# A change to a kernel

A Trainium2 kernel in Tile. Each change is traced through the code before it is run; then its result is given, and at the end why.

## The inputs

From the reference program:

~~~python
D_MODEL = 1024
BATCH = 1
SEQ = 1024
DEPTH = 2
CHUNK = 64
Q_BLOCK = 128
N_MIXERS = 2
N_HEADS = 16
HEAD_DIM = 64
D_ATT = N_HEADS * HEAD_DIM
SSM_GROUP = 16
D_SSM = D_MODEL
N_GROUPS = D_SSM // SSM_GROUP
STATE = 64
_FF_RAW = -(-8 * D_MODEL // 3)
D_FF = -(-_FF_RAW // 256) * 256
N_FOX = (DEPTH + 1) // 2
N_S5 = DEPTH // 2
EPS = 1e-6
DT_MIN = 1e-3
DT_MAX = 1e-1
kernel_name = 'hybrid_fox_s5_sandwich_trunk'
~~~

The reference program's inputs, by name, type and shape:

~~~text
x: float32 [1, 1024, 1024]
fox_w_in: float32 [1, 1024, 4112]
fox_b_f: float32 [1, 16]
fox_q_gain: float32 [1, 64]
fox_k_gain: float32 [1, 64]
fox_w_out: float32 [1, 1024, 1024]
s5_w_in: float32 [1, 1024, 1024]
s5_log_dt: float32 [1, 64]
s5_lam_re: float32 [1, 64, 64]
s5_lam_im: float32 [1, 64, 64]
s5_b_re: float32 [1, 64, 64, 16]
s5_b_im: float32 [1, 64, 64, 16]
s5_c_re: float32 [1, 64, 16, 64]
s5_c_im: float32 [1, 64, 16, 64]
s5_d: float32 [1, 1024]
s5_w_glu: float32 [1, 1024, 1024]
s5_w_out: float32 [1, 1024, 1024]
mix_pre_gain: float32 [2, 1024]
mix_post_gain: float32 [2, 1024]
ffn_pre_gain: float32 [2, 1024]
ffn_post_gain: float32 [2, 1024]
ffn_w_gate: float32 [2, 1024, 2816]
ffn_w_up: float32 [2, 1024, 2816]
ffn_w_down: float32 [2, 2816, 1024]
~~~

## The kernel

This version passes the check below. Parts that the changes do not touch are left out, as marked.

~~~python
import math
from contextlib import ExitStack
import concourse.bass as bass
import concourse.tile as tile
from concourse import mybir
from concourse.masks import make_identity
from concourse._compat import with_exitstack
F32 = mybir.dt.float32
F32R = mybir.dt.float32r
AF = mybir.ActivationFunctionType
ALU = mybir.AluOpType
P = 128
D = 1024
NT = 8
NH = 16
HD = 64
FF = 2816
NF = FF // P
EPS = 1e-6
NEG = -1e30
NPG = 35
LNEXP = 'natural_log_exp_and_others'
MAGIC = 1.5 * 2.0 ** 23
PROJ = (0, 1)
GP = 0
AX = 1.0
PTB = (2,)
PVB = (3,)
def f32(ap):
    return ap.bitcast(F32)
class Rings:
    def __init__(self, tc, pool, n):
        self.pool, self.n, self.uid, self.r = pool, n, 0, {}
    def set(self, **rings):
        for k, v in rings.items():
            self.r[k] = [list(v), 0]
    def __call__(self, ring, shape=(P, D), dt=F32):
        r = self.r[ring]
        pg = r[0][r[1] % len(r[0])]
        r[1] += 1
        self.uid += 1
        return self.pool.tile(list(shape), dt, tag=f"p{pg}", name=f"{ring}_{self.uid}")
def weave(*streams):
    st = [[g, 0.0, max(t, 1e-6)] for g, t in streams]
    while st:
        s = min(st, key=lambda e: e[1] / e[2])
        try:
            s[1] += next(s[0])
        except StopIteration:
            st.remove(s)
def run(g):
    for _ in g:
        pass
def chain(*gs):
    for g in gs:
        yield from g
class Trunk:
    def __init__(self, ctx, tc, A, out):
        self.tc, self.nc, self.A, self.out = tc, tc.nc, A, out
        nc = self.nc
        mk = lambda name, bufs, **k: ctx.enter_context(tc.tile_pool(name=name, bufs=bufs, **k))
        self.cst = mk("cst", 1)
        self.hp = mk("hp", 4)
        self.pp = mk("pp", 1)
        self.sm = mk("sm", 4)
        self.psS = mk("psS", 2, space=bass.MemoryType.PSUM)
        self.psb = mk("psb", 1, space=bass.MemoryType.PSUM)
        self.dr = mk("dr", 1, space=bass.MemoryType.DRAM)
        self.uid = 0
        self.R = Rings(tc, self.pp, NPG)
        self.R.set(raw=[0, 1, 2], wh=[3, 4], wl=[5, 6])
        self.B = {}
        c = self.cst
        self.ident = c.tile([P, P], F32, name="ident")
        make_identity(nc, self.ident)
        self.eps = c.tile([P, 1], F32, name="eps")
        nc.vector.memset(self.eps, EPS)
        self.one = c.tile([P, 1], F32, name="one")
        nc.vector.memset(self.one, 1.0)
        self.lsub, self.proj = nc.vector, PROJ
        self.W, self.loaded, self.cut, self.taken, self.done = [], [], [], 0, {None}
    def nm(self, s):
        self.uid += 1
        return f"{s}{self.uid}"
    def S(self, name, shape=(P, D)):
        return self.psS.tile(list(shape), F32, tag="S", name=self.nm(name))
    def pb(self, ring, shape=(P, 512)):
        r = self.B.setdefault(ring, [0])
        bank = ring[r[0] % len(ring)]
        r[0] += 1
        return self.psb.tile(list(shape), F32, tag=f"b{bank}", name=self.nm(f"b{bank}_"))
    def small(self, name, shape=(P, 1)):
        return self.sm.tile(list(shape), F32, tag=name, name=self.nm(name))
    def dram(self, name, shape):
        return self.dr.tile(list(shape), F32, tag=name, name=name)
    def bcast(self, v, n, parts=P):
        return bass.AP(tensor=v.tensor, offset=v.offset, ap=[[0, parts], [1, n]])
    def plan(self, *items):
        self.W += items
    def _load(self, i):
        if i < len(self.W) and i == len(self.loaded) and self.W[i][3] in self.done:
            src, shape = self.W[i][:2]
            raw = self.R("raw", shape)
            self.nc.sync.dma_start(raw, src)
            self.loaded.append(raw)
    def _cut(self, i):
        if i < len(self.W) and i == len(self.cut) and self.W[i][4] in self.done:
            self._load(i)
            src, shape, rings = self.W[i][:3]
            raw = self.loaded[i]
            if callable(rings):
                self.cut.append(rings(raw))
            else:
                h, l = self.R(rings[0], shape, F32R), self.R(rings[1], shape, F32R)
                self.split(h, l, raw)
                self.cut.append((h, l))
            self._load(i + 1)
            self._load(i + 2)
    def split(self, h, l, src):
        self.nc.scalar.copy(h, src)
        self.lsub.tensor_sub(l, src, f32(h))
    def take(self, ahead=1):
        i = self.taken
        self.taken += 1
        for j in range(i, i + 1 + ahead):
            self._cut(j)
        return self.cut[i]
    def cols(self, W, col):
        return (W[:, col:col + P].rearrange("(k p) n -> p k n", p=P), (P, 8, P), ("wh", "wl"), None, None)
    def rows(self, W, row, rings):
        return (W[row:row + P, :], (P, D), rings, None, None)
    def mm3(self, ps, lh, ll, rh, rl, start, stop):
        mm = self.nc.tensor.matmul
        mm(ps, lh, rh, start=start, stop=False)
        mm(ps, lh, rl, start=False, stop=False)
        mm(ps, ll, rh, start=False, stop=stop)
    def fm(self, ps, w, hT, half):
        wh, wl = w
        h, l = hT[half]
        for k in range(8):
            self.mm3(ps, wh[:, k, :], wl[:, k, :], h[:, k, :], l[:, k, :], k == 0, k == 7)
            if k % 4 == 3:
                yield 2.6
    def new_hT(self):
        return [tuple(self.hp.tile([P, 8, 512], F32R, tag="H", name=self.nm("hT")) for _ in range(2))
                for _ in range(2)]
    def rstd(self, src, junk, cuts=1, out=None):
        nc = self.nc
        V = nc.vector
        ss, n = self.small("ss"), D // cuts
        for i in range(cuts):
            s = slice(i * n, i * n + n)
            part = self.small("sp") if i else ss
            nc.scalar.activation(junk[:, s], src[:, s], AF.Square, accum_out=part)
            if i:
                V.tensor_add(ss, ss, part)
        rt = self.small("rt")
        self.sqrt = nc.scalar.activation(rt, ss, AF.Sqrt, bias=self.eps, scale=1.0 / D)
        v, t, rr = self.small("vv"), self.small("tt"), self.small("rr") if out is None else out
        V.tensor_scalar(v, ss, -0.5 / D, -0.5 * EPS, op0=ALU.mult, op1=ALU.add)
        V.reciprocal(rr, rt)
        V.scalar_tensor_tensor(t, rr, v, rr, op0=ALU.mult, op1=ALU.mult)
        V.scalar_tensor_tensor(rr, t, 1.5, rr, op0=ALU.add, op1=ALU.mult)
        return rr
    def norm(self, src, gain, out, pool=False):
        nc = self.nc
        rr = self.rstd(src, out)
        if pool:
            nc.gpsimd.tensor_mul(out, src, gain)
            self.poolop = nc.gpsimd.tensor_scalar(out, out, rr, 1.0, op0=ALU.mult, op1=ALU.mult)
        else:
            nc.vector.scalar_tensor_tensor(out, src, rr, gain, op0=ALU.mult, op1=ALU.mult)
    def to_fm(self, xn, hl, banks):
        nc = self.nc
        for k0 in (0, 4):
            ps = self.pb(banks, (P, 4, P))
            for k in range(4):
                nc.tensor.transpose(ps[:, k, :], xn[:, (k0 + k) * P:(k0 + k + 1) * P], self.ident)
            h, l = hl(k0)
            nc.scalar.copy(h, ps)
            nc.vector.tensor_sub(l, ps, f32(h))
    def hT_dst(self, hT, tb):
        h, l = hT[tb // 4]
        c = (tb % 4) * P
        return lambda k0: (h[:, k0:k0 + 4, c:c + P], l[:, k0:k0 + 4, c:c + P])
    def gain(self, ring, v):
        g = self.R(ring)
        self.nc.sync.dma_start(g, self.bcast(v, D))
        return g
    def fox_setup(self):
        nc, A, c = self.nc, self.A, self.cst
        self.bones = c.tile([P, P], F32R, name="bones")
        nc.vector.memset(f32(self.bones), 0.0)
        for i in range(2):
            nc.vector.memset(f32(self.bones[i * 64:i * 64 + 64, i * 64:i * 64 + 64]), 1.0)
        self.cmask = c.tile([P, P], F32, name="cmask")
        nc.gpsimd.memset(self.cmask, 0.0)
        nc.gpsimd.affine_select(out=self.cmask, in_=self.cmask, compare_op=ALU.is_ge, fill=NEG, base=0,
                                pattern=[[-1, P]], channel_multiplier=1)
        self.gcol = []
        for nm_, s in (("fox_q_gain", HD ** -0.5), ("fox_k_gain", 1.0)):
            t = c.tile([P, 1], F32, name=nm_ + "c")
            v = A[nm_]
            for i in range(2):
                nc.sync.dma_start(t[i * 64:i * 64 + 64, :],
                                  bass.AP(tensor=v.tensor, offset=v.offset, ap=[[1, HD], [1, 1]]))
            nc.vector.tensor_scalar_mul(t, t, -0.5 * s)
            self.gcol.append(t)
        self.bf = c.tile([NH, 1], F32, name="bf")
        v = A["fox_b_f"]
        nc.sync.dma_start(self.bf, bass.AP(tensor=v.tensor, offset=v.offset, ap=[[1, NH], [1, 1]]))
        self.wf = self.R("wf", (P, 8, 48), F32R)
        raw = self.R("wr", (P, 8, NH))
        nc.sync.dma_start(raw, A["fox_w_in"][0][:, 4 * D:4 * D + NH].rearrange("(k p) n -> p k n", p=P))
        nc.gpsimd.memset(f32(self.wf[:, :, NH:32]), 0.0)
        nc.gpsimd.tensor_copy(self.wf[:, :, 0:NH], raw)
        nc.gpsimd.tensor_sub(self.wf[:, :, 32:48], raw, f32(self.wf[:, :, 0:NH]))
        self.negc = self.dram("negc", [NH, D])
    def forget_logits(self, hT):
        nc, R = self.nc, self.R
        wfs = self.wf
        z, t1, ones = (R("fg", (NH, D)) for _ in range(3))
        nc.gpsimd.memset(ones, 1.0)
        for hf in range(2):
            ps = self.pb(self.proj)
            h, l = hT[hf]
            for k in range(8):
                if k == 7:
                    for k2 in range(8):
                        nc.tensor.matmul(ps[0:NH], wfs[:, k2, 0:NH], l[:, k2, :], start=False, stop=False)
                nc.tensor.matmul(ps[0:48], wfs[:, k, 0:48], h[:, k, :], start=(k == 0), stop=(k == 7))
            s = slice(hf * 512, hf * 512 + 512)
            nc.scalar.copy(t1[:, s], ps[32:48])
# ... lines 234 to 236 left out
    def forget_sum(self):
        nc = self.nc
        z, t1, ones = self.fgt
        nc.scalar.activation(t1, z, AF.Abs)
        nc.scalar.activation(t1, t1, AF.Exp, scale=-1.0)
        nc.scalar.activation(t1, t1, AF.Ln, bias=self.one[0:NH])
        nc.vector.tensor_scalar_mul(z, z, -1.0)
        nc.vector.scalar_tensor_tensor(t1, z, 0.0, t1, op0=ALU.max, op1=ALU.add)
        nc.vector.tensor_tensor_scan(z, ones, t1, 0.0, op0=ALU.mult, op1=ALU.add)
        nc.sync.dma_start(self.negc, z)
    def qk_proj(self, w, hT, hf, st):
        nc = self.nc
        if "p" not in st:
            st["p"] = [self.R(f"p{i}", dt=F32R) for i in st["pages"]]
        ps = self.pb(self.proj)
        yield from self.fm(ps, w, hT, hf)
        X, Y = st[hf] = self.R("pt", (P, 2, 512)), self.R("pt", (P, 2, 512), F32R)
        nc.scalar.activation(X[:, 0], ps, AF.Square)
        nc.vector.tensor_copy(X[:, 1], ps)
        nc.scalar.copy(Y[:, 0], X[:, 0])
        nc.vector.tensor_sub(Y[:, 1], X[:, 0], f32(Y[:, 0]))
    def qk_norm(self, which, hf, st):
        nc = self.nc
        X, Y = st[hf]
        p2 = self.pb(self.proj)
        nc.tensor.matmul(p2, self.bones, Y[:, 0], start=True, stop=False)
        nc.tensor.matmul(p2, self.bones, Y[:, 1], start=False, stop=True)
        t, qs, r = X[:, 0], X[:, 1], f32(Y[:, 0])
        nc.scalar.activation(Y[:, 0], p2, AF.Ln, bias=self.eps, scale=1.0 / HD)
# ... lines 266 to 281 left out
    def v_proj(self, w, hT, res, between):
# ... lines 283 to 286 left out
        def tr(hf):
            p2 = self.pb(self.proj, (P, 4, 2, HD))
            for i in range(4):
                tb = hf * 4 + i
                nc.tensor.transpose(p2[:, i].rearrange("p a b -> p (a b)"), vf[:, tb * P:tb * P + P], self.ident)
            nc.scalar.copy(vt[hf][:, :, :, 0:HD], p2)
            nc.vector.tensor_sub(vt[hf][:, :, :, HD:P], p2, f32(vt[hf][:, :, :, 0:HD]))
        for hf in range(2):
            ps = self.pb(self.proj)
            yield from self.fm(ps, w, hT, hf)
            nc.scalar.copy(vf[:, hf * 512:hf * 512 + 512], ps)
            if hf:
                tr(0)
                yield 0.5
            else:
                yield from between
        tr(1)
        yield 0.5
    def qkv(self, hT, res, hp):
        v = []
        q = dict(pages=[9, 11] if hp == 0 else self.qkp[0])
        k = dict(pages=[7, 8, 10] if hp == 0 else self.qkp[1])
        self.qkp = [q["pages"][0], k["pages"][0]], ([12, 13, 14] if hp == 0 else self.qkp[2]), [q["pages"][1]] + k["pages"][1:]
        if hp == 0:
            self.lsub = self.nc.gpsimd
            with self.tc.issue_after(self.poolop.ins):
                wq, wk = self.take(), self.take(0)
            self.lsub = self.nc.vector
            yield from self.qk_proj(wq, hT, 0, q)
# ... lines 316 to 318 left out
            self.proj = (0, 1, 2, 3)
            with self.tc.issue_after(self.sqrt.ins):
                self.nc.scalar.preload_act_table_set(LNEXP)
            self.forget_sum()
            yield from self.qk_norm(0, 0, q)
            yield from self.qk_proj(wk, hT, 1, k)
            wv = self.take()
            yield from self.qk_norm(1, 0, k)
            yield from self.qk_norm(0, 1, q)
        else:
            wk = self.take()
            yield from self.qk_proj(wk, hT, 0, k)
            yield from self.qk_proj(wk, hT, 1, k)
            wq = self.take()
            yield from self.qk_norm(1, 0, k)
            yield from self.qk_proj(wq, hT, 0, q)
            yield from self.qk_norm(1, 1, k)
            yield from self.qk_proj(wq, hT, 1, q)
            wv = self.take()
            yield from self.qk_norm(0, 0, q)
        last = self.qk_norm(0, 1, q) if hp else self.qk_norm(1, 1, k)
        yield from self.v_proj(wv, hT, v, last)
        res.update(q=q["p"], k=k["p"], v=v)
    def gate(self, hp, o, hT, og_d):
        nc = self.nc
        w = self.take()
        sg = self.R("pt")
        og = self.R("pt" if hp < 7 else "ogk", (P, 8, P))
        for hf in range(2):
            ps = self.pb(self.proj)
            yield from self.fm(ps, w, hT, hf)
            nc.scalar.copy(sg[:, hf * 512:hf * 512 + 512], ps)
        a = nc.scalar.activation(sg, sg, AF.Sigmoid)
        with self.tc.issue_after(a.ins):
            b = nc.scalar.preload_act_table_set(LNEXP)
        nc.vector.tensor_mul(og, o[hp].rearrange("p (a b) -> p b a", b=8), sg.rearrange("p (a b) -> p b a", b=8))
        if hp < 7:
            nc.sync.dma_start(og_d[hp * P:hp * P + P, :], og.rearrange("p a b -> p (a b)"))
        else:
            self.lastk = og
        self.done.add(f"og{hp}" if hp < 7 else "og")
    def attend(self, c, o):
        nc = self.nc
        units = [(h, qb) for h in range(NH) for qb in range(8)]
        An, pt, Pt, pv = {}, {}, {}, {}
        def load_bias(h):
            An[h] = self.R("An")
            nc.sync.dma_start(An[h], self.bcast(self.negc[h:h + 1, :], D))
        def scores(h, qb):
# ... lines 368 to 372 left out
            for c0 in range(0, nk, 512):
                c1 = min(c0 + 512, nk)
                nc.tensor.matmul(ps[:, c0:c1], q[:, qs], k[:, c0:c1], start=True, stop=False)
                nc.tensor.matmul(ps[:, c0:c1], q[r, qs], kl[r, c0:c1], start=False, stop=True)
            nc.vector.tensor_add(ps[:, qs], ps[:, qs], self.cmask)
            m, nm = self.small("mx"), self.small("nm")
# ... lines 379 to 386 left out
        def transposes(h, qb):
# ... lines 388 to 392 left out
            for g in range(0, qb + 1, 4):
                n = min(4, qb + 1 - g)
                p2 = self.pb(PTB, (P, 4, P))
                for i in range(n):
                    nc.tensor.transpose(p2[:, i], p[:, (g + i) * P:(g + i + 1) * P], self.ident)
                th, tl = pt[h, j][g // 4]
                dh, dl = th[:, 0:n, qq * P:qq * P + P], tl[:, 0:n, qq * P:qq * P + P]
                nc.scalar.copy(dh, p2[:, 0:n])
                nc.vector.tensor_sub(dl, p2[:, 0:n], f32(dh))
        def values(h, j):
# ... lines 403 to 406 left out
            if j % 2 == 0:
                pv[h] = self.pb(PVB)
            out = pv[h][:, (j % 2) * 256:(j % 2) * 256 + 256]
            last = 2 * j + 1
            seq = [(0, 0)] + [(kb, i) for kb in range(1, last + 1) for i in (0, 1)] + [(0, 1)]
            t = pt.pop((h, j))
            for n_, (kb, i) in enumerate(seq):
                lo = P if kb == last else 0
                nc.tensor.matmul(out[:, lo:], vt[kb // 4][:, kb % 4, h2, :], t[kb // 4][i][:, kb % 4, lo:],
                                 start=(n_ == 0), stop=(n_ == len(seq) - 1))
            if j % 2:
# ... lines 418 to 439 left out
    def fox(self, hT, og_d, begin, outr):
        c = [{} for _ in range(8)]
        o = [None] * 8
        weave((self.qkv(hT, c[0], 0), 11.0), (begin, 4.0))
        self.proj = PROJ
        self.R.set(pt=list(range(25, 29)))
        att = self.attend(c, o)
        held = [next(att)]
        def until(hp):
            while held and held[0][1] <= hp:
                yield held[0][0]
                held.clear()
                for x in att:
                    held.append(x)
                    break
        for hp in range(8):
            if hp == 7:
                a, f, b = self.qkp
                pages = f + [15, 16, 29, 33] + a + b + [17, 18, 19, 20]
                self.R.set(woh=pages[0::2], wol=pages[1::2], **outr)
            fill = [self.pre_out(4)] if hp == 7 else [self.qkv(hT, c[hp + 1], hp + 1)]
            if hp:
                fill.insert(GP, self.gate(hp - 1, o, hT, og_d))
            weave((until(hp), 28.5 * AX), (chain(*fill), 34.0 * (hp < 7) + 10.4 * (hp > 0)))
        run(self.gate(7, o, hT, og_d))
    def pre_out(self, n):
        self.wo_pre = []
        for _ in range(n):
            self.wo_pre.append(self.take())
            yield 2.0
    def out_proj(self, xload, gpost, gpre, x_d):
        nc, R = self.nc, self.R
        ws = self.wo_pre
        act = self.take()
        while len(ws) < 8:
            ws.append(self.take())
        hT = self.new_hT()
        g1, g2 = self.gain("gn", gpost), self.gain("gn", gpre)
        def after(tb, ps):
            x, y = R("x"), R("y")
            nc.sync.dma_start(x, xload(tb))
            self.norm(ps, g1, y)
            nc.vector.tensor_add(x, x, y)
            nc.sync.dma_start(x_d[:, tb, :], x)
            y = R("y")
            self.norm(x, g2, y)
            return y
        pend = []
        for tb in range(8):
            sh, sl = act if tb == 0 else self.take()
            ps = self.S("pso")
            for k in range(8):
# ... lines 492 to 500 left out
    def ffn_plan(self, i, sizes, extra=()):
        A = self.A
# ... lines 503 to 508 left out
        for fs in parts + [()]:
            for f in fs[:1]:
                self.plan(self.cols(Wg, f * P), self.cols(Wu, f * P))
            for f in prev:
                self.plan(self.rows(Wd, f * P, ("wdh", "wdl")))
            if not fs:
                self.plan(*extra)
            for f in fs[1:]:
# ... lines 517 to 519 left out
    def ffn(self, parts, hT, finish, beside=iter(()), extra=0):
        nc, R = self.nc, self.R
        m = [None] * 8
        def gu(f):
            wg = self.take()
            wu = self.take()
            pg, pu = self.S("pg"), self.S("pu")
            s = R("s")
            gh, gl = R("gh", dt=F32R), R("gl", dt=F32R)
            for hf in range(2):
                c = slice(hf * 512, hf * 512 + 512)
                run(self.fm(pg[:, c], wg, hT, hf))
                with self.tc.issue_after(self.sqrt.ins):
                    nc.scalar.activation(s[:, c], pg[:, c], AF.Silu)
                run(self.fm(pu[:, c], wu, hT, hf))
                nc.vector.tensor_mul(s[:, c], s[:, c], pu[:, c])
                nc.scalar.copy(gh[:, c], s[:, c])
                nc.vector.tensor_sub(gl[:, c], s[:, c], f32(gh[:, c]))
            return gh, gl
        def down(fs, g, pi):
            w = [self.take() for f in fs]
            n = len(fs)
            for tb in range(8):
# ... lines 543 to 545 left out
                for nh in range(2):
                    c = slice(nh * 512, nh * 512 + 512)
                    ps = self.pb((0, 1, 2, 3))
                    for j in range(n):
                        self.mm3(ps, g[j][0][:, t], g[j][1][:, t], w[j][0][:, c], w[j][1][:, c], j == 0, j == n - 1)
                    if pi == 0:
                        nc.scalar.copy(m[tb][:, c], ps)
                    else:
                        nc.vector.tensor_add(m[tb][:, c], m[tb][:, c], ps)
                if pi == len(parts) - 1:
                    finish(tb, m[tb])
                    if tb < extra:
                        self.take()
        prev = None
        for pi, fs in enumerate(parts):
            g = [gu(fs[0])]
            if prev is not None:
                down(*prev)
            next(beside, None)
            for f in fs[1:]:
                g.append(gu(f))
                next(beside, None)
            prev = (fs, g, pi)
        down(*prev)
    def exp(self, x, out, tmp):
        V = self.nc.vector
# ... lines 572 to 587 left out
    def s5_small(self):
        nc, A, c, R = self.nc, self.A, self.cst, self.R
        V = nc.vector
# ... lines 591 to 593 left out
        def tmp2():
            cnt[0] += 1
            return rw[:, cnt[0] - 1, 0:2]
        for i, k in enumerate(("s5_lam_re", "s5_lam_im")):
            nc.sync.dma_start(rw[:, i], A[k][0].rearrange("(a b) p -> a (b p)", b=2))
        dt = rw[:, 4, 64:66]
        nc.sync.dma_start(dt, A["s5_log_dt"][0].rearrange("(a b) -> a b", b=2))
        self.exp(dt, dt, tmp2)
        dtb = dt[:, :, None].to_broadcast([32, 2, HD])
        for i in range(2):
            V.tensor_mul(rw[:, 2 + i].rearrange("a (b p) -> a b p", b=2), rw[:, i].rearrange("a (b p) -> a b p", b=2), dtb)
        ps = self.pb((0, 1, 2, 3), (P, 4, 32))
        for i in range(4):
            nc.tensor.transpose(ps[:, i], rw[:, i], self.ident[0:32, 0:32])
        w = R("s5t1", (P, 32, 32))
        used = [0]
        def tmp():
            used[0] += 1
            return w[:, used[0] - 1]
        L = [tmp() for _ in range(4)]
# ... lines 614 to 621 left out
        m8 = self.m8 = c.tile([P, 32], F32, name="m8")
# ... lines 623 to 625 left out
        hpi = c.tile([P, 1], F32, name="hpi")
        V.memset(hpi, math.pi / 2)
        ang, n, r, sn, cs = (w[:, 8 + 3 * i:11 + 3 * i] for i in range(5))
        used[0] = 23
        for i, k in enumerate((1.0, 8.0, 128.0)):
            V.tensor_scalar_mul(ang[:, i], th, k)
        C1 = 6.28125
# ... lines 633 to 647 left out
        v = A["mix_pre_gain"][1]
        nc.sync.dma_start(self.g5, bass.AP(tensor=v.tensor, offset=v.offset, ap=[[1, P], [P, 8]]))
        R2 = R2[:, 0:512].rearrange("p (i n a) -> p i n a", i=2, n=8)
        for X in (pw, R1, R2):
# ... lines 652 to 659 left out
        def powers(X, top):
            n = 1
            while n < top:
                c_ = min(n, top - n)
                self.cmul(X[:, 0, n + 1:n + 1 + c_], X[:, 1, n + 1:n + 1 + c_], X[:, 0, 1:1 + c_], X[:, 1, 1:1 + c_],
                          X[:, 0, n:n + 1].to_broadcast([P, c_, 32]), X[:, 1, n:n + 1].to_broadcast([P, c_, 32]),
                          kk[:, 0, :c_], kk[:, 1, :c_])
                n += c_
# ... lines 668 to 670 left out
        z = self.z = c.tile([P, 2, 32], F32, name="z5")
# ... lines 672 to 684 left out
    def cmul(self, ore, oim, xr, xi, yr, yi, k1, k2):
        tt = self.nc.vector.tensor_tensor
        tt(k1, xr, yr, op=ALU.mult)
        tt(k2, xi, yi, op=ALU.mult)
        tt(ore, k1, k2, op=ALU.subtract)
        tt(k1, xr, yi, op=ALU.mult)
        tt(k2, xi, yr, op=ALU.mult)
        tt(oim, k1, k2, op=ALU.add)
    def s5_params(self):
        nc, A, R = self.nc, self.A, self.R
        for _ in range(4):
# ... lines 696 to 698 left out
        braw, kk = R("s5w0", (P, 2, 32, 16)), R("s5w1", (P, 2, 32, 16))
        for i, k in enumerate(("s5_b_re", "s5_b_im")):
            nc.sync.dma_start(braw[:, i], A[k][0].rearrange("(a b) p c -> (b p) a c", b=2))
        nc.vector.tensor_scalar_mul(braw[:, 1], braw[:, 1], -1.0)
        self.bb = R("bb", (P, 2, 32, 16))
        zr, zi = (self.z[:, i, :, None].to_broadcast([P, 32, 16]) for i in range(2))
        self.cmul(self.bb[:, 0], self.bb[:, 1], braw[:, 0], braw[:, 1], zr, zi, kk[:, 0], kk[:, 1])
        yield
        craw = [R(f"s5w{i}", (P, 8, 2, HD)) for i in range(2)]
        for i, k in enumerate(("s5_c_re", "s5_c_im")):
            for d in range(2):
                nc.sync.dma_start(craw[i][:, :, d], A[k][0].rearrange("(t g) c p -> (g c) t p", g=8))
        self.cc = R("cc", (P, 2, 32, 16))
        for i in range(2):
            ps = self.S("psC", (P, 8, P))
            for t in range(8):
                nc.tensor.transpose(ps[:, t], craw[i][:, t].rearrange("p d s -> p (d s)"), self.ident)
            for d in range(2):
                r = slice(d * 64, d * 64 + 64)
# ... lines 718 to 722 left out
        def finish(ch, bp):
            ps = self.S("psT", (P, 4, 2, P))
            for q in range(4):
                for i in range(2):
                    nc.tensor.transpose(ps[:, q, i], bp[:, i, q].rearrange("p j c -> p (j c)"), self.ident)
            T = R("s5w1", (P, D))
            nc.scalar.copy(T, ps.rearrange("p a b c -> p (a b c)"))
            nc.sync.dma_start(self.T_d[ch], T)
        bp = None
        for ch in range(8):
            if ch:
# ... lines 734 to 736 left out
            def e1(i):
                return self.R1[:, i, :, pr].rearrange("p n a -> p a n")[:, :, None, :].to_broadcast(sh)
            def e2(i):
                return self.R2[:, i, :, pr].rearrange("p n a -> p a n")[:, :, :, None].to_broadcast(sh)
            self.prod(G, rot[:, 0], e1(0), e2(0), e1(1), e2(1), ALU.subtract, k[:, 0])
            self.prod(G, rot[:, 1], e1(0), e2(1), e1(1), e2(0), ALU.add, k[:, 1])
# ... lines 743 to 750 left out
    def pwr(self, i, o, pr):
        return self.pw[:, i, o:o + 8, pr].rearrange("p n a -> p a n")[:, :, :, None].to_broadcast((P, 4, 8, 16))
    def coef(self, X, i, pr):
        return X[:, i, pr, None, :].to_broadcast((P, 4, 8, 16))
    def prod(self, eng, out, x1, y1, x2, y2, op, k):
        eng.tensor_tensor(out, x1, y1, op=ALU.mult)
        eng.tensor_tensor(k, x2, y2, op=ALU.mult)
        eng.tensor_tensor(out, out, k, op=op)
    def s5_tables(self, ch):
        nc, R = self.nc, self.R
        V, G = nc.vector, nc.gpsimd
# ... lines 762 to 764 left out
        nc.sync.dma_start(T.rearrange("p a b c -> p (a b c)"), self.T_d[ch])
        half = [slice(i * 64, i * 64 + 64) for i in range(2)]
        cp, kg = R("cp", (P, 4, 2, 8, 16)), R("kg", (P, 2, 4, 8, 16))
        for i, op in enumerate((ALU.add, ALU.subtract)):
            G.tensor_tensor(kg[:, 0], self.coef(self.cc, i, pr), self.pwr(0, 0, pr), op=ALU.mult)
            G.tensor_tensor(kg[:, 1], self.coef(self.cc, 1 - i, pr), self.pwr(1, 0, pr), op=ALU.mult)
            for gi in range(2):
                nc.scalar.copy(self.bs[half[i], :, gi], self.bb[half[gi], i, pr])
                G.tensor_tensor(cp[half[i], :, gi], kg[half[gi], 0], kg[half[gi], 1], op=op)
        cp = cp.rearrange("p q g t c -> p q g (t c)")
        self.tab[ch] = cp, T, rot
        yield 0.1
        dd = self.cst.tile([16, 8, 16], F32, tag="dd", name=self.nm("dd"))
        v = self.A["s5_d"][0]
        nc.sync.dma_start(dd.rearrange("p a b -> p (a b)"),
                          bass.AP(tensor=v.tensor, offset=v.offset + ch * P, ap=[[0, 16], [1, P]]))
        G.tensor_mul(dd, dd, self.ident[0:16, None, 0:16].to_broadcast([16, 8, 16]))
        KT = R("bp", (16, 4, 2, P))
        for gi in range(2):
            pk = self.pb((2, 3), (P, 4, P))
            for q in range(4):
                nc.tensor.matmul(pk[0:16, q], self.bs[:, q, gi], cp[:, q, gi], start=True, stop=True)
            nc.scalar.copy(KT[:, :, gi], pk[0:16])
        yield 1.7
        KT = KT.rearrange("p q g n -> p (q g) n")
        G.tensor_add(KT[:, :, 0:16], KT[:, :, 0:16], dd)
        if ch < 2:
            self.M.append(R("M", (P, 8, P)))
            G.memset(self.M[ch], 0.0)
        M = self.M[ch % 2]
        for j in range(8):
            s = 7 - j
            nc.sync.dma_start(M[j * 16:j * 16 + 16, :, s * 16:], KT[:, :, 0:P - s * 16])
        yield 0.1
    def s5_states(self, ch):
        nc, R = self.nc, self.R
        V = nc.vector
        cp, T, rot = self.tab[ch]
        cs, sn = rot[:, 0], rot[:, 1]
        ps = self.S("psu", (P, 8, P))
        for g in range(8):
            nc.tensor.transpose(ps[:, g], self.U[ch][:, g].rearrange("p j c -> p (j c)"), self.ident)
        u = R("u", (P, 8, P))
        nc.scalar.copy(u, ps)
        yield 0.9
        E = [self.pb((0, 1), (P, 4, P)) for _ in range(2)]
        for q in range(4):
            for gi in range(2):
                r = slice(gi * 64, gi * 64 + 64)
                for i in range(2):
                    nc.tensor.matmul(E[i][r, q], T[:, q, i, r], u[:, 2 * q + gi], start=True, stop=True)
        yield 3.4
        Z, k = R("Z", (P, 2, 4, P)), R("k", (P, 2, 4, P))
        V.tensor_mul(Z[:, 0], cs, E[0])
        V.tensor_mul(k[:, 0], sn, E[1])
        V.tensor_mul(Z[:, 1], cs, E[1])
        V.tensor_mul(k[:, 1], sn, E[0])
        V.tensor_add(Z[:, 0], Z[:, 0], k[:, 0])
        V.tensor_sub(Z[:, 1], Z[:, 1], k[:, 1])
        yield 0.1
        for i in range(2):
            for q in range(4):
                V.tensor_tensor_scan(k[:, i, q], self.m8[:, 4 * ch + q:4 * ch + q + 1].to_broadcast([P, P]), Z[:, i, q],
                                     0.0, op0=ALU.mult, op1=ALU.add)
        yield 0.1
        S = R("S5", (P, 4, 2, P))
        V.memset(S[:, :, :, 0:1], 0.0)
        a, b_ = slice(0, P - 1), slice(1, P)
        for i, op in enumerate((ALU.subtract, ALU.add)):
            V.tensor_mul(Z[:, 0, :, a], cs[:, :, a], k[:, i, :, a])
            V.tensor_mul(Z[:, 1, :, a], sn[:, :, a], k[:, 1 - i, :, a])
            for gi in range(2):
                r, r2 = slice(i * 64, i * 64 + 64), slice(gi * 64, gi * 64 + 64)
                V.tensor_tensor(S[r, :, gi, b_], Z[r2, 0, :, a], Z[r2, 1, :, a], op=op)
        self.st[ch] = u, S
        yield 0.1
    def s5_out(self, ch, yT):
        nc, R = self.nc, self.R
        cp, M = self.tab[ch][0], self.M[ch % 2]
        u, S = self.st[ch]
        Y = R("Y", (P, 8, P))
        for gi in range(2):
            py = self.pb((2, 3), (P, 4, P))
            for q in range(4):
                nc.tensor.matmul(py[:, q], u[:, 2 * q + gi], M[:, 2 * q + gi], start=True, stop=False)
                nc.tensor.matmul(py[:, q], S[:, q, gi], cp[:, q, gi], start=False, stop=True)
            nc.scalar.activation(Y.rearrange("p t (q g c) -> p g q t c", g=2, c=16)[:, gi],
                                 py.rearrange("p q (t c) -> p q t c", c=16), AF.Gelu_apprx_tanh)
            yield 2.6
        yield 0.1
        ps = self.S("psY", (P, 8, P))
        for t in range(8):
            nc.tensor.transpose(ps[:, t], Y[:, t], self.ident)
        for hf in range(2):
            h, l = yT[hf]
            src = ps[:, hf * 4:hf * 4 + 4].rearrange("p a b -> p (a b)")
            nc.scalar.copy(h[:, ch], src)
            nc.vector.tensor_sub(l[:, ch], src, f32(h[:, ch]))
        yield 0.9
    def s5_w_in_cut(self, k):
        def cut(raw):
            if k == 0:
                self.wi5 = self.new_hT()
            for hf in range(2):
                h, l = self.wi5[hf]
                s = raw[:, hf * 512:hf * 512 + 512]
                self.nc.scalar.copy(h[:, k], s)
                self.nc.gpsimd.tensor_sub(l[:, k], s, f32(h[:, k]))
        return cut
    def s5_in(self, tb, x, rr):
        nc = self.nc
        h, l = self.R("ih", (P, 8, P), F32R), self.R("il", (P, 8, P), F32R)
        for k0 in (0, 4):
            ps = self.pb((0, 1, 2, 3), (P, 4, P))
            for k in range(4):
                nc.tensor.transpose(ps[:, k], x[:, (k0 + k) * P:(k0 + k + 1) * P], self.ident)
            for k in range(4):
                g = self.g5[:, k0 + k:k0 + k + 1]
                nc.scalar.activation(h[:, k0 + k], ps[:, k], AF.Copy, scale=g)
            for k in range(4):
                g = self.g5[:, k0 + k:k0 + k + 1]
                nc.vector.scalar_tensor_tensor(l[:, k0 + k], ps[:, k], g, f32(h[:, k0 + k]), op0=ALU.mult,
                                               op1=ALU.subtract)
        pu = self.S("psU", (P, 2, 512))
        for hf in range(2):
            wh, wl = self.wi5[hf]
            for k in range(8):
                self.mm3(pu[:, hf], h[:, k], l[:, k], wh[:, k], wl[:, k], k == 0, k == 7)
            for c in range(4):
                u, p = self.U[4 * hf + c][:, :, 7 - tb], pu[:, hf, c * P:c * P + P].rearrange("p (g c) -> p g c", c=16)
                if c % 2:
                    nc.scalar.activation(u, p, AF.Copy, scale=rr)
                else:
                    nc.vector.tensor_scalar_mul(u, p, rr)
    def s5_mix(self):
        yT = self.new_hT()
        st = {0: self.s5_states(0), 1: self.s5_states(1)}
        ts = {ch: self.s5_tables(ch) for ch in range(2, 8)}
        def step(d, ch, n=1):
            for _ in range(n):
                if ch in d:
                    next(d[ch], None)
        step(ts, 2)
        step(st, 0, 8)
        step(st, 1, 2)
        for ch in range(8):
            if ch == 2:
                self.R.set(bp=[11, 32])
            out = self.s5_out(ch, yT)
            step(st, ch + 1)
            next(out)
            next(out)
            step(st, ch + 1)
            step(ts, ch + 2)
            step(ts, ch + 3)
            if ch + 2 < 8:
                st[ch + 2] = self.s5_states(ch + 2)
                step(st, ch + 2)
            if ch == 6:
                self.glu_start(yT)
            step(st, ch + 1)
            next(out, None)
            next(out, None)
            step(st, ch + 2)
            step(ts, ch + 2)
        return yT
    def glu_start(self, yT):
        self.R.set(wh=[4, 3], wl=[6, 5])
        w = self.take()
        self.glu0 = [(ps, self.fm(ps, w, yT, hf)) for hf, ps in enumerate((self.pb((0, 1)), self.pb((0, 1))))]
        for ps, g in self.glu0:
            next(g)
    def glu(self, yT, gs_d):
        nc, R = self.nc, self.R
        self.wo_pre = []
        for f in range(8):
            w = self.take() if f else None
            gt = R("gt" if f < 7 else "gtk")
            if f >= 1:
                self.wo_pre.append(self.take())
            for hf in range(2):
                s = slice(hf * 512, hf * 512 + 512)
                ps, g = (self.pb((0, 1, 2, 3)), None) if f else self.glu0[hf]
                run(g or self.fm(ps, w, yT, hf))
                sg = R("sg5", (P, 512))
                nc.scalar.activation(sg, ps, AF.Sigmoid)
                h, l = yT[hf]
                nc.vector.tensor_add(gt[:, s], f32(h[:, f]), f32(l[:, f]))
                nc.vector.tensor_mul(gt[:, s], gt[:, s], sg)
            if f < 7:
                nc.sync.dma_start(gs_d[f * P:f * P + P, :], gt)
                if f == 6:
                    self.done.add("gs6")
            else:
                self.lastk = gt.rearrange("p (a b) -> p a b", b=P)
        self.done.add("gs")
@with_exitstack
def trunk(ctx: ExitStack, tc: tile.TileContext, A, out):
    T = Trunk(ctx, tc, A, out)
    nc, R = T.nc, T.R
    rg = lambda a, b: list(range(a, b))
    Wi = A["fox_w_in"][0]
    og_d = T.dram("og_d", [D, D])
    gs_d = T.dram("gs_d", [D, D])
    x1_d, x2_d, x3_d = (T.dram(f"x{i}_d", [P, 8, D]) for i in (1, 2, 3))
    def wo(W, k):
        return T.rows(W, k * P, ("woh", "wol"))
    def act_plan(src, name):
        def cut(tb):
            def f(raw):
                h, l = R("wh", (P, 8, P), F32R), R("wl", (P, 8, P), F32R)
                T.split(h[:, 0:7], l[:, 0:7], raw)
                T.split(h[:, 7], l[:, 7], T.lastk[:, tb])
                return h, l
            return f
        return [(src[0:7 * P, tb * P:tb * P + P].rearrange("(k p) n -> p k n", p=P), (P, 7, P), cut(tb), name + "6",
                  name) for tb in range(8)]
    for hp in range(8):
        if hp == 0:
            T.plan(*(T.cols(Wi, j * D) for j in range(3)))
        it = [[T.cols(Wi, j * D + (hp + 1) * P) for j in (1, 0, 2)]] if hp < 7 else []
        if hp:
            it.insert(GP, [T.cols(Wi, 3 * D + (hp - 1) * P)])
        for x in it:
            T.plan(*x)
    act = act_plan(og_d, "og")
    wos = [wo(A["fox_w_out"][0], k) for k in range(8)]
    T.plan(*wos[:4], T.cols(Wi, 3 * D + 7 * P), act[0], *wos[4:], *act[1:])
    parts0 = T.ffn_plan(0, [2] * 11,
                        [T.rows(A["s5_w_in"][0], k * P, T.s5_w_in_cut(k)) for k in range(8)])
    for f in range(8):
        T.plan(T.cols(A["s5_w_glu"][0], f * P))
        if f >= 1:
            T.plan(wo(A["s5_w_out"][0], f - 1))
    act = act_plan(gs_d, "gs")
    T.plan(act[0], wo(A["s5_w_out"][0], 7), *act[1:])
    parts1 = T.ffn_plan(1, [2] * 9 + [4])
    OUTR = dict(woh=rg(7, 15), wol=rg(15, 23), x=[23, 24], y=[25, 26, 27], gn=[28, 29, 30])
    FFNR = dict(gh=rg(7, 10), gl=rg(10, 13), wdh=rg(13, 16), wdl=rg(16, 19), m=rg(19, 27), s=[27, 28])
    OUT0 = dict(x=[23, 24], y=[25, 26, 27],
                gn=[21, 22], ogk=[32])
    R.set(**FFNR)
    R.set(pw=[29], R1=[30], R2=[31], s5t0=[34], s5t1=[32], s5t2=[33], s5w0=[28], s5w1=[32], fx=[32, 4], fj=[28, 6], ih=[7, 10], il=[13, 16],
          U=[8, 9, 11, 12, 14, 15, 17, 18], bb=[34], cc=[33], kg=[28],
          cp=[21, 7, 2], T=[22, 13], M=[23, 16], rot=[24, 10], bp=[32], u=[25, 8], Z=[19], k=[20], S5=[26, 9], Y=[27],
          gt=[31, 32], sg5=[33], gtk=[34])
    R.set(**{f"p{i}": [i] for i in range(7, 15)}, vt=rg(15, 19), pth=rg(19, 22), ptl=rg(22, 25), pt=rg(25, 29) + [23, 24], An=[29, 30], Pt=[31, 32],
          o=[33, 34], x=[15, 16, 17, 18, 22, 13], y=[30, 12, 14], gn=[33], wf=[34], wr=[32], fg=[19, 20, 21])
    x0 = A["x"][0]
    hT = T.new_hT()
    g0 = []
    def first_norm(tbs, banks):
        for tb in tbs:
            T.norm(xs[tb], g0[0], ys[tb], tb % 2 == 1)
            T.to_fm(ys[tb], T.hT_dst(hT, tb), banks)
            yield 1.0
    xs, ys = {}, {}
    for tb in range(8):
        xs[tb], ys[tb] = R("x"), R("y")
        nc.sync.dma_start(xs[tb], x0[tb * P:tb * P + P, :])
        if tb == 0:
            g0.append(T.gain("gn", A["mix_pre_gain"][0]))
        if tb == 3:
            T._load(0)
            T._load(1)
    T.fox_setup()
    run(first_norm(range(0, 4), (0, 1, 2, 3)))
    T.fox(hT, og_d, first_norm(range(4, 8), (2, 3)), OUT0)
    xr = x0.rearrange("(p b) d -> p b d", b=8)
    hT = T.out_proj(lambda tb: xr[:, tb, :], A["mix_post_gain"][0], A["ffn_pre_gain"][0], x1_d)
# ... lines 1035 to 1038 left out
    def fin0(tb, m):
        if not gp:
            gp.append(T.gain("s", A["ffn_post_gain"][0]))
            R.set(wh=[3], wl=[5])
        x = R("fx")
        nc.sync.dma_start(x, x1_d[:, tb, :])
        rr = T.rstd(m, R("fj"))
        nc.vector.scalar_tensor_tensor(m, m, rr, gp[0], op0=ALU.mult, op1=ALU.mult)
        nc.vector.tensor_add(m, x, m)
        nc.sync.dma_start(x2_d[:, tb, :], m)
        ys.append((m, T.rstd(m, R("fj"), out=T.rr5[:, tb:tb + 1])))
# ... lines 1050 to 1054 left out
    for tb in range(8):
        T.s5_in(tb, *ys[tb])
        if tb in (5, 7):
            run(T.s5_tables(int(tb == 7 and 5 < 7)))
    yT = T.s5_mix()
    R.set(raw=[0, 1, 2], **OUTR)
    T.glu(yT, gs_d)
    hT = T.out_proj(lambda tb: x2_d[:, tb, :], A["mix_post_gain"][1], A["ffn_pre_gain"][1], x3_d)
    R.set(**FFNR)
    R.set(gh=[7, 8, 9, 29], gl=[10, 11, 12, 30], wdh=[13, 14, 15, 31], wdl=[16, 17, 18, 32])
    gp1 = []
    def fin1(tb, m):
        if not gp1:
            R.set(x=[3, 4], y=[5, 6], j=[0, 1])
            gp1.append(T.gain("s", A["ffn_post_gain"][1]))
        x, y = R("x"), R("y")
        nc.sync.dma_start(x, x3_d[:, tb, :])
        cuts = 2 if tb == 7 else 1
        n = D // cuts
        for i in range(0, D, n):
            (nc.gpsimd if tb < 6 else nc.vector).tensor_mul(y[:, i:i + n], m[:, i:i + n], gp1[0][:, i:i + n])
        rr = T.rstd(m, R("j"), cuts)
        for i in range(0, D, n):
# ... lines 1078 to 1081 left out
_INS = ['x', 'fox_w_in', 'fox_b_f', 'fox_q_gain', 'fox_k_gain', 'fox_w_out', 's5_w_in', 's5_log_dt', 's5_lam_re',
        's5_lam_im', 's5_b_re', 's5_b_im', 's5_c_re', 's5_c_im', 's5_d', 's5_w_glu', 's5_w_out', 'mix_pre_gain',
        'mix_post_gain', 'ffn_pre_gain', 'ffn_post_gain', 'ffn_w_gate', 'ffn_w_up', 'ffn_w_down']
_OUTS = [((1, 1024, 1024), 'float32')]
def kernel(**inputs):
# ... lines 1087 to 1093 left out
    for name in _INS:
        a = _np.ascontiguousarray(inputs[name])
        arrays[f"in_{name}_dram"] = a
        args[name] = nc.dram_tensor(f"in_{name}_dram", a.shape, _mybir.dt.from_np(a.dtype), kind="ExternalInput").ap()
    outs = []
    for i, (shape, dtype) in enumerate(_OUTS):
        dt = _mybir.dt.from_np(_np.dtype(dtype))
        outs.append(nc.dram_tensor(f"out_{i}_dram", shape, dt, kind="ExternalOutput").ap())
    with _tile.TileContext(nc) as tc:
        trunk(tc, args, outs[0])
    r = _run(nc, [arrays], core_ids=[0])
    return r.results[0]["out_0_dram"]
~~~

## The check

Each version is built for the chip and then run in the instruction-level simulator with its race detector on. The run must end, and the outputs must be finite and agree with the reference within bounds. A version can fail by a data race, a semaphore race, a deadlock, NaN or inf, wrong values, a read of memory that it has not written, or a refusal by the build. The simulator fills memory that was never written with NaN and refuses most reads of bytes that still belong to an earlier tile. Tile gives a tile its slot at its first write; tiles of one tag take their slots in the order in which the code first writes them, while other ready work may be reordered; a deadlock over slots is found when the kernel is built. The race detector takes semaphore waits and drains, with what follows from them, as order. Queue order serves between TensorE's matmuls and transposes, except in the row-tile case below; on another engine it does not order a compute instruction's write after an earlier compute instruction's read, whatever the distance. It also counts as data races, when nothing orders them, two engines on one PSUM bank and 32-partition quadrant, reads included; two matmuls from different row tiles of one tiling mode into one bank and quadrant; and two Pool instructions in which different Q7 cores both read or both write the same 16 partitions, the cores being counted from each operand's start partition. A wait on an engine's compute instruction covers its earlier compute instructions. Most reads of SBUF or PSUM bytes last written under another tensor's name are refused, padding included.

## Change 1, to the kernel above

~~~diff
--- before.py
+++ after.py
@@ -134,13 +134,13 @@
         mm(ps, lh, rh, start=start, stop=False)
         mm(ps, lh, rl, start=False, stop=False)
         mm(ps, ll, rh, start=False, stop=stop)
-    def fm(self, ps, w, hT, half):
+    def fm(self, ps, w, hT, half, step=4):
         wh, wl = w
         h, l = hT[half]
         for k in range(8):
             self.mm3(ps, wh[:, k, :], wl[:, k, :], h[:, k, :], l[:, k, :], k == 0, k == 7)
-            if k % 4 == 3:
-                yield 2.6
+            if k % step == step - 1:
+                yield 0.65 * step
     def new_hT(self):
         return [tuple(self.hp.tile([P, 8, 512], F32R, tag="H", name=self.nm("hT")) for _ in range(2))
                 for _ in range(2)]
@@ -854,7 +854,7 @@
         yield 0.1
         ps = self.S("psY", (P, 8, P))
         for t in range(8):
-            nc.tensor.transpose(ps[:, t], Y[:, t], self.ident)
+            self.ytr = nc.tensor.transpose(ps[:, t], Y[:, t], self.ident)
         for hf in range(2):
             h, l = yT[hf]
             src = ps[:, hf * 4:hf * 4 + 4].rearrange("p a b -> p (a b)")
@@ -912,6 +912,9 @@
                 self.R.set(bp=[11, 32])
             out = self.s5_out(ch, yT)
             step(st, ch + 1)
+            if ch == 7:
+                with self.tc.issue_after(self.ytr.ins):
+                    next(gl)
             next(out)
             next(out)
             step(st, ch + 1)
@@ -921,7 +924,8 @@
                 st[ch + 2] = self.s5_states(ch + 2)
                 step(st, ch + 2)
             if ch == 6:
-                self.glu_start(yT)
+                gl = self.glu_start(yT)
+                next(gl)
             step(st, ch + 1)
             next(out, None)
             next(out, None)
@@ -930,21 +934,31 @@
         return yT
     def glu_start(self, yT):
         self.R.set(wh=[4, 3], wl=[6, 5])
-        w = self.take()
-        self.glu0 = [(ps, self.fm(ps, w, yT, hf)) for hf, ps in enumerate((self.pb((0, 1)), self.pb((0, 1))))]
-        for ps, g in self.glu0:
+        self.glu0 = {}
+        def start(f, ps):
+            w = self.take()
+            self.glu0[f] = [(p, self.fm(p, w, yT, hf, 2)) for hf, p in enumerate(ps)]
+            for _ in range(2):
+                for p, g in self.glu0[f]:
+                    next(g)
+        ps = self.S("pglu", (P, 2, 512))
+        start(0, [ps[:, 0], ps[:, 1]])
+        yield
+        for p, g in self.glu0[0]:
             next(g)
+        start(1, [self.pb((0, 1)) for _ in range(2)])
+        yield
     def glu(self, yT, gs_d):
         nc, R = self.nc, self.R
         self.wo_pre = []
         for f in range(8):
-            w = self.take() if f else None
+            w = self.take() if f not in self.glu0 else None
             gt = R("gt" if f < 7 else "gtk")
             if f >= 1:
                 self.wo_pre.append(self.take())
             for hf in range(2):
                 s = slice(hf * 512, hf * 512 + 512)
-                ps, g = (self.pb((0, 1, 2, 3)), None) if f else self.glu0[hf]
+                ps, g = self.glu0[f][hf] if f in self.glu0 else (self.pb((0, 1, 2, 3)), None)
                 run(g or self.fm(ps, w, yT, hf))
                 sg = R("sg5", (P, 512))
                 nc.scalar.activation(sg, ps, AF.Sigmoid)
~~~

### Trace

1. The diff in order.
 - `fm` gains `step=4`; with the default it yields 2.6 after k=3 and k=7, as before.
 - `s5_out` stores the last psY transpose in `self.ytr`; no buffer changes.
 - `s5_mix`, ch 7: `next(gl)` runs inside `issue_after(self.ytr.ins)`, before the first `next(out)`.
 - `s5_mix`, ch 6: `gl` is created and advanced once.
 - `glu_start` becomes a generator. f=0 gets an S tile `pglu` (P,2,512), two banks. f=1 gets two tiles from b0/b1 and makes a second `take()`. Rings wh, wl and raw, and those of the next plan item, are touched.
 - `glu` skips `take()` and `pb` for every f in `glu0`.

2. `fm` with step 2: the yields come after k=1, 3, 5, 7. In `start`, two `next` per half issue k=0..3. At ch 6 the yT blocks written so far are 0..5, since block ch is written by the third step of `s5_out(ch)`; k up to 3 is safe. At ch 7, one more `next` per half issues k=4,5, blocks 4 and 5, also written. `start(1, ...)` issues k=0..3. `run(g)` later does 6,7 for f=0 and 4..7 for f=1, after ch 7 ended. start/stop are still k==0 and k==7. Each half owns its own bank, so one group's first matmul clears no other group's bits. Closed.

3. Does `pglu` starve psS (two bufs, one tag)? `pglu` takes one slot from ch 6 until `glu` reads it. After it in the code come psY(6) and psY(7); psu(7) was written at ch 5. The psY tiles cycle through the other slot, and each is released by its copy and subtract. `out_proj`'s `pso` follows the Sigmoids of f=0. Nothing that releases `pglu` waits for `pso`. Closed.

4. b0/b1 at ch 7: the E tiles of `s5_states(7)` come from the step at the end of ch 5, and the multiplies that read them are issued at the first step of ch 6. So both banks become free before `start(1)` needs them. `py` uses b2 and b3. In `glu`, f=2 asks for ring (0,1,2,3), a different counter; any bank held by f=1 is freed by its Sigmoid, issued earlier. That one holds up too.

5. `issue_after(self.ytr.ins)`: at ch 7 `ytr` is the ch 6 transpose, already issued. The added edges run from later TensorE instructions to it; no backward edge. Closed.

6. Order of `take()` against the plan. The plan is glu0, glu1, wo0, glu2, wo1, glu3, wo2, ..., then act[0], wo7. `start(0)` takes glu0, `start(1)` takes glu1; in `glu`, f=1 then takes wo0, f=2 takes glu2 then wo1. Each consumer gets the right item.

7. But `take(ahead=1)` also cuts the next item: `for j in range(i, i + 1 + ahead): self._cut(j)`. At ch 6, glu0 and glu1 are cut into wh [4,3] and wl [6,5]. At ch 7, the `take()` for glu1 finds glu1 cut and cuts wo0, whose two gates are `None`. That calls `self.R("woh", ...)` and `self.R("wol", ...)` inside `s5_mix`. Before the change, only glu0 was taken there, and wo0 was cut by the take at f=1 in `glu`, after `R.set(raw=[0, 1, 2], **OUTR)`.

8. Which pages does wo0 get now? The last printed setting of woh/wol is in `fox` at hp 7: `pages = f + [15, 16, 29, 33] + a + b + [17, 18, 19, 20]`. Running `qkp`:
 - hp 0: ([9,7],[12,13,14],[11,8,10])
 - hp 1: ([9,12],[11,8,10],[7,13,14])
 - hp 2: ([9,11],[7,13,14],[12,8,10])
 - hp 3: ([9,7],[12,8,10],[11,13,14])
 - hp 4: ([9,12],[11,13,14],[7,8,10])
 - hp 5: ([9,11],[7,8,10],[12,13,14])
 - hp 6: ([9,7],[12,13,14],[11,8,10])
 - hp 7: ([9,12],[11,8,10],[7,13,14])

 So pages = [11,8,10,15,16,29,33,9,12,7,13,14,17,18,19,20], woh = [11,10,16,33,12,13,17,19], wol = [8,15,29,9,7,14,18,20]. The first layer's eight wo cuts advance each counter to 8, and 8 % 8 = 0: wo0 of the second layer gets h on p11 and l on p8.

9. Does the early use of p8 itself lock? u(7) sits on p8 (`u=[25, 8]`, index 7 odd). wo0's l waits for the reads of u(7) by `s5_out(7)`, which come later in the code but need nothing from wo0. Other ready work may pass, so this wait resolves. p11 waits for its last U or KT user, also independent.

10. After `s5_mix`, `OUTR` sets woh=7..14 and wol=15..22 and zeroes both counters. The intended map was wo_k on pages 7+k and 15+k. Now wo0 does not consume a position:
 - wo1: h p7, l p15
 - wo2: h p8, l p16
 - wo3: h p9, l p17
 - wo4: h p10, l p18
 - wo5: h p11, l p19
 - wo6: h p12; wo7: h p13

 wo2's h is a new tile of tag p8 while wo0's l holds it; wo5's h meets wo0's h on p11. Each tag has one slot (`pp`, bufs 1).

11. When is wo0's l released? It stays in `self.wo_pre[0]`, which `out_proj` uses as `ws[0]` in its `for k in range(8)` for all eight tb. The loop body is partly left out, but eight ws are gathered and k runs over eight. wo2's h cannot be written until the last read of ws[0] at tb 7. The tb 0 group needs ws[2], so it cannot finish; `pso` has only two S slots, so tb 2 and later cannot start, and the last read of ws[0] is never reached. That is a cycle: wo2's write → release of wo0 → tb 7 → tb 0 → wo2's write. No reordering breaks it, since p8's tiles are first written in code order.

12. Could an unseen line reset woh/wol before ch 7? Lines 1035 to 1038, 1050 to 1054 and others are left out. Even if OUTR's woh/wol lists had been set earlier, wo0 would sit on p7/p15, and the zeroed counters would send wo1 to p7/p15, the same cycle. Only pages outside OUTR's would escape, and no printed line gives such pages.

13. Weighing: the PSUM, yT and ordering places close. The look-ahead of `take()` cuts wo0 before its rings are set, and the later reset hands its pages out again while it lives. This is met on every schedule, when slots are allocated in the build; no race or wrong value precedes it. The forecast is a slot deadlock.

Verdict before the run: it deadlocks (chance of passing: 6 in 100).

### Result

The version deadlocked.

~~~text
DeadlockException: Deadlock detected!
Tile x_1238_15524 (needed by I-15526, InstDMACopy from kernel.py::480) is waiting for a slot of tag 'p23' of pool 'pp' (bufs=1); all of that tag's slots are held by x_1226_15322.
Tile x_1244_15625 (needed by I-15627, InstDMACopy from kernel.py::480) is waiting for a slot of tag 'p24' of pool 'pp' (bufs=1); all of that tag's slots are held by x_1232_15423.
Tile woh_1173_14890 (needed by I-14892, InstTensorCopy from kernel.py::120) is waiting for a slot of tag 'p8' of pool 'pp' (bufs=1); all of that tag's slots are held by wol_1152_14693.
Tile raw_1179_14901 (needed by I-14902, InstDMACopy from kernel.py::104) is waiting for a slot of tag 'p1' of pool 'pp' (bufs=1); all of that tag's slots are held by raw_1166_14822.
Tile raw_1211_15182 (needed by I-15183, InstDMACopy from kernel.py::104) is waiting for a slot of tag 'p2' of pool 'pp' (bufs=1); all of that tag's slots are held by raw_1197_15045.
If the tiles on a line above must be live at the same time, raise bufs= for their tag or give some of them another tag.
  line 1116, in kernel: with _tile.TileContext(nc) as tc:
~~~

## Trying a fix

Steps 7, 10 and 11 found it: woh_1173_14890 waits for p8, held by wol_1152_14693, the low half of wo0. A repair can make the second `take()` in `start` stop at glu1, leaving wo0 to the take in `glu`, after OUTR is set.

~~~diff
--- before.py
+++ after.py
@@ -937,5 +937,5 @@
         self.glu0 = {}
         def start(f, ps):
-            w = self.take()
+            w = self.take(1 - f)
             self.glu0[f] = [(p, self.fm(p, w, yT, hf, 2)) for hf, p in enumerate(ps)]
             for _ in range(2):
~~~

At f=0 the take still cuts glu0 and glu1; at f=1 it becomes `take(0)` and cuts nothing. The take of wo0 in `glu` then cuts wo0 onto p7 and p15 and glu2 onto p4 and p6, as in the passing kernel. The two-stage matmuls, `pglu` and the early f=1 banks stay. The remaining risk is a PSUM or ordering fault hidden by the build deadlock; the closed steps on these hold, so it weighs little. Chance of passing: 90 in 100.

The patched version passed the check.

The run confirms that with `take(1 - f)` the build orders the slots and the check passes; the patched version was not run on a chip. The patch cures the fault and keeps both early glu parts, giving up only the unwanted early cut of wo0. The forecast's "At f=0 the take still cuts glu0 and glu1" and "glu2 onto p4 and p6" are false: on the printed lines glu0 is cut earlier, on p3 and p5, so glu1 gets p4 and p6 and glu2 gets p3 and p5.

## Why change 1 failed

The rule is Tile's: a tile waits for a slot of its tag, and each page tag of pool `pp` has one. `R.set` zeroes a ring's counter and deals its pages again, whether or not a tile cut earlier still lives on one. The same `R.set` stands in the passing kernel. There only glu0 was taken inside `s5_mix`, so the look-ahead stopped at glu1 and no output weight was cut before the reset.

On a chip. The build stops while the instructions are being ordered, so no program exists and nothing reaches a chip.

The trace in hindsight. Steps 7, 8, 10 and 11 decided it; the message's p8 line, a woh waiting on a wol, bears out the page list of step 8.

Step 2 says block ch "is written by the third step of `s5_out(ch)`". The yields are 2.6, 2.6, 0.1, 0.9, so it is the fourth; blocks 0 to 5 are written in time either way.

Step 7 says "At ch 6, glu0 and glu1 are cut into wh [4,3] and wl [6,5]". On the printed lines the take of the last `s5_w_in` item, likely the last extra `self.take()` in `down`, already looks ahead to glu0, under `R.set(wh=[3], wl=[5])` from `fin0`. Only glu1 is then cut at ch 6, on p4 and p6. The cut of wo0 at ch 7 is the same either way.

Step 12 says "Only pages outside OUTR's would escape". After the reset wo1 to wo7 take p7 to p13 and p15 to p21, so p14 and p22 would escape too.

Step 11 rested partly on left-out lines of `out_proj`, and step 12 on left-out lines of `trunk`. The result settles that no unseen line moved wo0 off p8, and the patched version shows that stopping the look-ahead at glu1 is enough.

To carry over. When a change moves a `take()` with look-ahead to before an `R.set` that re-deals ring pages, list which plan items the look-ahead now cuts under the old rings, and whether the re-dealt pages meet them while they are live.
